# A change to a kernel

A Trainium2 kernel in Tile for eight cores. Each change is traced through the code before it is run; then its result is given, and at the end why.

## The inputs

From the reference program:

~~~python
D_MODEL = 1024
BATCH = 1
SEQ = 256
DEPTH = 2
RET_HEADS = 4
RET_DK = 64
RET_DV = 128
FOX_HEADS = 4
FOX_DH = 64
MEM_HEADS = 4
MEM_DH = 64
MEM_LEN = 256
D_MIX = RET_HEADS * RET_DV + FOX_HEADS * FOX_DH + MEM_HEADS * MEM_DH
RET_CHUNK = 128
Q_BLOCK = 128
D_FF = 2752
N_EXPERTS = 8
TOP_K = 2
ROPE_BASE = 10000.0
EPS = 1e-6
N_DENSE = (DEPTH + 1) // 2
N_MOE = DEPTH // 2
IN_SPLIT = (RET_HEADS * RET_DK, RET_HEADS * RET_DK, RET_HEADS * RET_DV, RET_HEADS * RET_DV,
            FOX_HEADS * FOX_DH, FOX_HEADS * FOX_DH, FOX_HEADS * FOX_DH, FOX_HEADS,
            MEM_HEADS * MEM_DH)
IN_COLS = sum(IN_SPLIT)
kernel_name = "hybrid_retention_fox_memory_moe_trunk"
_drawn_inputs = setup_float32
def setup_float32(seed: int = 0) -> dict:
    key = jax.random.key(0)
    ks = jax.random.split(key, 22)
    f32 = jnp.float32
    def w(k, shape, fan_in):
        return jax.random.normal(k, shape, f32) * (fan_in ** -0.5)
    def gain(k, shape):
        return 1.0 + 0.02 * jax.random.normal(k, shape, f32)
    return {
        "x": jax.random.normal(ks[0], (BATCH, SEQ, D_MODEL), f32),
        "mem": jax.random.normal(ks[1], (BATCH, MEM_LEN, D_MODEL), f32),
        "attn_norm_g": gain(ks[2], (DEPTH, D_MODEL)),
        "w_in": w(ks[3], (DEPTH, D_MODEL, IN_COLS), D_MODEL),
        "forget_bias": jax.random.uniform(ks[4], (DEPTH, FOX_HEADS), f32, minval=1.0, maxval=3.0),
        "fox_q_norm_g": gain(ks[5], (DEPTH, FOX_DH)),
        "fox_k_norm_g": gain(ks[6], (DEPTH, FOX_DH)),
        "mem_q_norm_g": gain(ks[7], (DEPTH, MEM_DH)),
        "mem_k_norm_g": gain(ks[8], (DEPTH, MEM_DH)),
        "mem_norm_g": gain(ks[9], (DEPTH, D_MODEL)),
        "w_mem_kv": w(ks[10], (DEPTH, D_MODEL, 2 * MEM_HEADS * MEM_DH), D_MODEL),
        "out_norm_g": gain(ks[11], (DEPTH, D_MIX)),
        "w_out": w(ks[12], (DEPTH, D_MIX, D_MODEL), D_MIX),
        "ffn_norm_g": gain(ks[13], (DEPTH, D_MODEL)),
        "dense_w_gate": w(ks[14], (N_DENSE, D_MODEL, D_FF), D_MODEL),
        "dense_w_up": w(ks[15], (N_DENSE, D_MODEL, D_FF), D_MODEL),
        "dense_w_down": w(ks[16], (N_DENSE, D_FF, D_MODEL), D_FF),
        "router_w": w(ks[17], (N_MOE, D_MODEL, N_EXPERTS), D_MODEL),
        "expert_w_gate": w(ks[18], (N_MOE, N_EXPERTS, D_MODEL, D_FF), D_MODEL),
        "expert_w_up": w(ks[19], (N_MOE, N_EXPERTS, D_MODEL, D_FF), D_MODEL),
        "expert_w_down": w(ks[20], (N_MOE, N_EXPERTS, D_FF, D_MODEL), D_FF),
    }
def setup_float32(seed=0):
    import zlib
    import numpy as np
    out = dict(_drawn_inputs(seed))
    spreads = {}
    factors = {'fox_k_norm_g': 4.857, 'mem_k_norm_g': 2.827}
    for name, (base, spread) in spreads.items():
        noise = np.random.default_rng([zlib.crc32(name.encode()), seed]).standard_normal(out[name].shape)
        drawn = base * np.exp(spread * noise) if base else spread * noise
        out[name] = __import__('jax').numpy.asarray(drawn.astype(out[name].dtype))
    for name, factor in factors.items():
        out[name] = (out[name] * factor).astype(out[name].dtype)
    return out
def setup_inputs():
    return {k: jnp.asarray(v).astype(jnp.bfloat16) for k, v in setup_float32(0).items()}
~~~

## The kernel

This version passes the check below.

~~~python
import math
import ml_dtypes
import numpy as np
import concourse.bass as bass
from concourse import mybir
ALL = ("core_a", "core_b", "hbm")
F32 = mybir.dt.float32
BF = mybir.dt.bfloat16
F16 = mybir.dt.float16
U32 = mybir.dt.uint32
AF = mybir.ActivationFunctionType
ALU = mybir.AluOpType
AX = mybir.AxisListType
EPS = 1e-6
P = 128
DFF = 2752
FS = DFF // 8
def input_shard_spec():
    return {
        "w_out": (None, None, ALL),
        "ffn_norm_g": (None, ALL),
        "dense_w_gate": (None, None, ALL),
        "dense_w_up": (None, None, ALL),
        "dense_w_down": (None, ALL, None),
        "expert_w_gate": (None, ALL, None, None),
        "expert_w_up": (None, ALL, None, None),
        "expert_w_down": (None, ALL, None, None),
    }
def _tables():
    f32 = np.zeros((8, P, 1024), np.float32)
    bf = np.zeros((8, P, 256 + 512 + 128 + 128 + 8), np.float32)
    half = 32
    inv = 10000.0 ** (-np.arange(half, dtype=np.float64) / half)
    for c in range(8):
        h, b = c // 2, c % 2
        lg = math.log(1.0 - 2.0 ** (-5.0 - h))
        q = b * P + np.arange(P)
        for blk in range(2):
            k = blk * P + np.arange(P)
            d = q[None, :] - k[:, None]
            f32[c, :, blk * P:(blk + 1) * P] = np.where(d >= 0, np.exp(lg * np.maximum(d, 0)), 0.0) / 8.0
        for off, pos in ((256, np.arange(256)), (768, q)):
            n = len(pos)
            ang = inv[:, None] * pos[None, :]
            f32[c, 0:32, off:off + n] = np.cos(ang)
            f32[c, 32:64, off:off + n] = np.cos(ang)
            f32[c, 0:32, off + n:off + 2 * n] = np.sin(ang)
            f32[c, 32:64, off + n:off + 2 * n] = -np.sin(ang)
        kk = np.arange(256)
        bf[c, :, 0:256] = np.where(kk[None, :] <= q[:, None], 0.0, -1e30)
        for jb in range(2):
            j = jb * P + np.arange(P)
            bf[c, :, 256 + jb * 256:512 + jb * 256] = (j[:, None] <= kk[None, :])
        bf[c, :, 768:896] = np.eye(P)
        bd = np.zeros((P, P))
        bd[:64, :64] = 1
        bd[64:, 64:] = 1
        bf[c, :, 896:1024] = bd
        bf[c, :, 1024] = c
    return f32, bf.astype(ml_dtypes.bfloat16)
def kernel(tc, ins, outs):
    nc = tc.nc
    pe, act, dve, pool = nc.tensor, nc.scalar, nc.vector, nc.gpsimd
    pid = nc.partition_id()
    hd = pid // 2
    b128 = (pid % 2) * P
    f32t, bft = _tables()
    ft_d = nc.inline_tensor(f32t, name="tabf")
    bt_d = nc.inline_tensor(bft, name="tabb")
    with tc.sbuf_pool(name="w", bufs=1) as wp, tc.sbuf_pool(name="s", bufs=1) as sp, \
            tc.sbuf_pool(name="t", bufs=2) as tp, \
            tc.sbuf_pool(name="u", bufs=1) as up, tc.sbuf_pool(name="a", bufs=1) as ap, tc.psum_pool(name="ps", bufs=8) as pp:
        cnt = [0]
        scope = ["g"]
        uoff = [10272 + 2048]
        aoff = [0]
        uid = [0]
        def U(shape, dt=BF, off=None):
            uid[0] += 1
            n = int(np.prod(shape[1:])) * (4 if dt == F32 else 2)
            o = uoff[0] if off is None else off
            if off is None:
                uoff[0] += (n + 31) // 32 * 32
            return up.tile(shape, dt, name=f"u{uid[0]}", offset=o)
        def enter(name, off=0):
            scope[0] = name
            cnt[0] = 0
            aoff[0] = off
        def W(shape, dt=BF, name=None):
            uid[0] += 1
            return wp.tile(shape, dt, name=name or f"w{uid[0]}")
        def S(shape, dt=F32):
            cnt[0] += 1
            if scope[0] == "g":
                return sp.tile(shape, dt, name=f"{scope[0]}{cnt[0]}")
            n = int(np.prod(shape[1:])) * (4 if dt in (F32, U32) else 2)
            o = aoff[0]
            aoff[0] += (n + 31) // 32 * 32
            return ap.tile(shape, dt, name=f"{scope[0]}{cnt[0]}", offset=o)
        def T(shape, dt=F32, tag="t"):
            return tp.tile(shape, dt, name=tag, bufs=1 if tag in ("junk", "fln", "nln", "mln", "mf", "xln", "oln") else 2)
        def PS(shape=None, dt=F32):
            return pp.tile(shape or [P, 512], dt, name="ps")
        x = ins["x"]
        xrow = U([P, 2, 1024])
        act.dma_start(out=xrow[:], in_=x[0].rearrange("(b p) d -> p b d", p=P))
        ft = W([P, 1024], F32)
        bt = W([P, 1032])
        act.dma_start(out=bt[:], in_=bt_d[bass.ds(pid, 1)].rearrange("o p n -> p (o n)"))
        vecA = W([8, P])
        pool.dma_start(out=vecA[:], in_=ins["attn_norm_g"][0].rearrange("(k p) -> k p", p=P))
        xsl = W([P, 2, P])
        pool.dma_start(out=xsl[:], in_=x[0][:, bass.ds(pid * P, P)].rearrange("(b p) d -> p b d", p=P))
        NV = 16 + 2 + 1 + 2 + 2 + 4
        vec = W([NV, P])
        V_MEM, V_FFN, V_ATT1, V_OR, V_OX, V_A, V_B = 0, 16, 18, 19, 21, 23, 25
        for l in range(2):
            pool.dma_start(out=vec[V_OR + l:V_OR + l + 1, :], in_=ins["out_norm_g"][l:l + 1, bass.ds(hd * P, P)])
            pool.dma_start(out=vec[V_OX + l:V_OX + l + 1, 0:64], in_=ins["out_norm_g"][l:l + 1, bass.ds(hd * 64 + 512, 64)])
            pool.dma_start(out=vec[V_OX + l:V_OX + l + 1, 64:128], in_=ins["out_norm_g"][l:l + 1, bass.ds(hd * 64 + 768, 64)])
        pool.dma_start(out=vec[V_A:V_A + 2, 0:64], in_=ins["mem_q_norm_g"][:, :])
        pool.dma_start(out=vec[V_A:V_A + 2, 64:128], in_=ins["fox_q_norm_g"][:, :])
        pool.dma_start(out=vec[V_B:V_B + 2, 0:64], in_=ins["mem_k_norm_g"][:, :])
        pool.dma_start(out=vec[V_B:V_B + 2, 64:128], in_=ins["fox_k_norm_g"][:, :])
        pool.dma_start(out=vec[V_MEM:V_MEM + 16, :], in_=ins["mem_norm_g"].rearrange("l (k p) -> (l k) p", p=P))
        pool.dma_start(out=vec[V_FFN:V_FFN + 2, :], in_=ins["ffn_norm_g"][:, :])
        pool.dma_start(out=vec[V_ATT1:V_ATT1 + 1, :], in_=ins["attn_norm_g"][1:2, bass.ds(pid * P, P)])
        fbr = W([1, 2])
        for l in range(2):
            pool.dma_start(out=fbr[0:1, l:l + 1], in_=ins["forget_bias"][l:l + 1, bass.ds(hd, 1)])
        act.dma_start(out=ft[:], in_=ft_d[bass.ds(pid, 1)].rearrange("o p n -> p (o n)"))
        wa, wv, wmem, wo = [], [], [], []
        def load_win(l):
            a = U([P, 8, 448], off=0)
            v = U([P, 8, 193], off=7168)
            src = ins["w_in"][l]
            def ld(dst, off, n):
                nc.sync.dma_start(out=dst, in_=src[:, bass.ds(off, n)].rearrange("(k p) c -> p k c", p=P))
            ld(a[:, :, 0:64], hd * 64 + 256, 64)
            ld(a[:, :, 64:128], hd * 64 + 1792, 64)
            ld(a[:, :, 128:192], hd * 64, 64)
            ld(a[:, :, 192:256], hd * 64 + 1536, 64)
            ld(a[:, :, 256:320], hd * 64 + 2308, 64)
            ld(v[:, :, 0:128], hd * 128 + 512, 128)
            ld(v[:, :, 128:192], hd * 64 + 2048, 64)
            ld(v[:, :, 192:193], hd + 2304, 1)
            ld(a[:, :, 320:448], hd * 128 + 1024, 128)
            wa.append(a)
            wv.append(v)
        memrow = U([P, 2, 1024])
        def load_wmem(l):
            m = W([P, 8, 128])
            src = ins["w_mem_kv"][l]
            for o in range(2):
                nc.sync.dma_start(out=m[:, :, o * 64:o * 64 + 64],
                                  in_=src[:, bass.ds(hd * 64 + o * 256, 64)].rearrange("(k p) c -> p k c", p=P))
            wmem.append(m)
        def load_wo(l):
            o = U([P, 8, P], off=10272)
            nc.sync.dma_start(out=o[:, 0:4, :], in_=ins["w_out"][l, 0:512].rearrange("(k p) d -> p k d", p=P))
            for i in range(2):
                nc.sync.dma_start(out=o[i * 64:i * 64 + 64, 4:8, :],
                                  in_=ins["w_out"][l, 512 + i * 256:768 + i * 256].rearrange("(k p) d -> p k d", p=64))
            wo.append(o)
        load_win(0)
        nc.sync.dma_start(out=memrow[:], in_=ins["mem"][0].rearrange("(b p) d -> p b d", p=P))
        load_wmem(0)
        load_wo(0)
        dg, du, dd = U([P, 8, FS]), U([P, 8, FS]), U([P, 3, 1024])
        nc.sync.dma_start(out=dg[:], in_=ins["dense_w_gate"][0].rearrange("(k p) f -> p k f", p=P))
        nc.sync.dma_start(out=du[:], in_=ins["dense_w_up"][0].rearrange("(k p) f -> p k f", p=P))
        nc.sync.dma_start(out=dd[:, 0:2, :], in_=ins["dense_w_down"][0, 0:256].rearrange("(k p) d -> p k d", p=P))
        nc.sync.dma_start(out=dd[0:88, 2, :], in_=ins["dense_w_down"][0, 256:344])
        rw = W([P, 8, 9])
        nc.sync.dma_start(out=rw[:, :, 0:8], in_=ins["router_w"][0].rearrange("(k p) e -> p k e", p=P))
        nc.sync.dma_start(out=rw[:, :, 8:9], in_=ins["router_w"][0][:, bass.ds(pid, 1)].rearrange("(k p) e -> p k e", p=P))
        eg, eu = W([P, 8, DFF]), W([P, 8, DFF])
        load_wmem(1)
        for k in range(0, 8, 2):
            for dst, nm in ((eg, "expert_w_gate"), (eu, "expert_w_up")):
                nc.sync.dma_start(out=dst[:, k:k + 2, :], in_=ins[nm][0, 0, k * P:(k + 2) * P].rearrange("(k p) f -> p k f", p=P))
        ident, bdiag = bt[:, 768:896], bt[:, 896:1024]
        onesf = W([P, P], F32)
        dve.memset(onesf[:], 1.0)
        onesb = W([P, P])
        dve.memset(onesb[:], 1.0)
        identf = W([P, P], F32)
        identh = W([P, P], F16)
        dve.tensor_copy(identh[:], ident)
        act.preload_act_table_set("natural_log_exp_and_others")
        dve.tensor_copy(identf[:], ident)
        def mm(out, lhsT, rhs, start=True, stop=True):
            pe.matmul(out, lhsT=lhsT, rhs=rhs, start=start, stop=stop)
        def rsqrt(out, in_, scale, bias, tag):
            act.activation(out, in_, AF.Ln, scale=scale, bias=bias)
            act.activation(out, out, AF.Exp, scale=-0.5)
        epsc = W([P, 1], F32)
        dve.memset(epsc[:], EPS)
        ybuf = [S([P, 8, 2, P], F16)] * 2
        xbuf = [S([P, 8, 256], F16) for _ in range(2)]
        xbuf.append(xbuf[0])
        pbuf = [S([8, 256], F32) for _ in range(3)]
        rsbuf = [S([P, 8, 256], F16)] * 2
        fin = ybuf[0][:].bitcast(BF)
        shared = [t[:] for t in ybuf[:1] + xbuf[:2] + pbuf + rsbuf[:1]]
        groups = [list(range(8))]
        with tc.collective(replica_groups=groups, shared_outs=shared, sems=11) as cc:
            sems = iter(cc.sems)
            def gather(dst, src, pat):
                s = next(sems)
                inc = cc.remote_dma_broadcast_einops(dst, src, remote_sem=s, repeat=pat)
                cc.wait_inc(s, inc, acquire=[dst])
            def a2a(dst, src):
                s = next(sems)
                inc = cc.remote_dma_broadcast_einops(dst, src, remote_sem=s, rearrange="R p S f -> S p R f")
                cc.wait_inc(s, inc, acquire=[dst])
            pv = PS([P, 8], BF)
            pe.transpose(pv[:], vecA[:], ident[0:8, 0:8])
            gA = S([P, 8])
            dve.tensor_copy(gA[:], pv[:])
            ssq = S([P, 2])
            junk = T([P, 1024], BF, tag="junk")
            act.activation(junk[:], xrow[:, 0, :], AF.Square, accum_out=ssq[:, 0:1])
            junk = T([P, 1024], BF, tag="junk")
            act.activation(junk[:], xrow[:, 1, :], AF.Square, accum_out=ssq[:, 1:2])
            part0 = S([1, 256])
            pr = PS()
            for b in range(2):
                mm(pr[0:1, b * P:(b + 1) * P], ssq[:, b:b + 1], identf[:])
            dve.tensor_copy(part0[:], pr[0:1, 0:256])
            xg0 = U([P, 8, 256], F16)
            for k2 in range(2):
                pt = PS([P, 4, 2, P], BF)
                for k in range(4):
                    for b in range(2):
                        pe.transpose(pt[:, k, b, :], xrow[:, b, (k2 * 4 + k) * P:(k2 * 4 + k + 1) * P], ident)
                for k in range(4):
                    kk = k2 * 4 + k
                    if k % 2 == 0:
                        act.activation(xg0[:, kk, :], pt[:, k].rearrange("p b t -> p (b t)"), AF.Copy, scale=gA[:, kk:kk + 1])
                    else:
                        dve.tensor_scalar(xg0[:, kk, :], pt[:, k].rearrange("p b t -> p (b t)"), gA[:, kk:kk + 1], None, ALU.mult)
            pv2 = PS([P, 64], BF)
            pe.transpose(pv2[:, 0:NV], vec[:], ident[0:NV, 0:NV])
            vc = S([P, NV])
            dve.tensor_copy(vc[:], pv2[:, 0:NV])
            gg = S([P, 2])
            dve.scalar_tensor_tensor(gg[:], vc[:, V_A:V_A + 2], 0.125, vc[:, V_B:V_B + 2], ALU.mult, ALU.mult)
            fbf = S([1, 2])
            dve.tensor_copy(fbf[:], fbr[:])
            pfb = PS()
            mm(pfb[:, 0:2], onesf[0:1, :], fbf[:])
            fb = S([P, 2])
            dve.tensor_copy(fb[:], pfb[:, 0:2])
            px = PS([P, 2, P], BF)
            for b in range(2):
                pe.transpose(px[:, b, :], xsl[:, b, :], ident)
            xres = S([P, 256])
            dve.tensor_copy(xres[:], px[:].rearrange("p b t -> p (b t)"))
            memg = [U([P, 8, 256], F16), U([P, 8, 256], F16, off=12320)]
            mssq = S([P, 2])
            for b in range(2):
                junk = T([P, 1024], BF, tag="junk")
                act.activation(junk[:], memrow[:, b, :], AF.Square, accum_out=mssq[:, b:b + 1])
            rmem = S([P, 2])
            rsqrt(rmem[:], mssq[:], 1.0 / 1024, epsc[:], "rm")
            pr = PS()
            for b in range(2):
                mb = T([P, 64], F32, tag="mb")
                dve.tensor_scalar(mb[:], onesf[:, 0:64], mssq[:, b:b + 1], None, ALU.mult)
                mm(pr[0:64, b * P:(b + 1) * P], mb[:], identf[:])
            epsm = S([64, 256], BF)
            dve.tensor_scalar(epsm[:], pr[0:64, 0:256], EPS / 16, 64 * EPS * EPS, ALU.mult, ALU.add)
            for k2 in range(2):
                pt = PS([P, 4, 2, P], BF)
                for k in range(4):
                    for b in range(2):
                        pe.transpose(pt[:, k, b, :], memrow[:, b, (k2 * 4 + k) * P:(k2 * 4 + k + 1) * P], ident)
                for l in range(2):
                    for k in range(4):
                        kk = k2 * 4 + k
                        g = vc[:, V_MEM + l * 8 + kk:V_MEM + l * 8 + kk + 1]
                        if (k + l) % 2 == 0:
                            act.activation(memg[l][:, kk, :], pt[:, k].rearrange("p b t -> p (b t)"), AF.Copy, scale=g)
                        else:
                            dve.tensor_scalar(memg[l][:, kk, :], pt[:, k].rearrange("p b t -> p (b t)"), g, None, ALU.mult)
            def mem_kv(l):
                enter(f"kv{l}", 24576)
                pk = PS()
                for k in range(8):
                    mm(pk[0:64, 0:256], wmem[l][:, k, 0:64], memg[l][:, k, :], k == 0, k == 7)
                sq = T([64, 256], BF, tag="msq")
                act.activation(sq[:], pk[0:64, 0:256], AF.Square)
                pn = PS()
                mm(pn[0:64, 0:256], onesb[0:64, 0:64], sq[:], True, False)
                mm(pn[0:64, 0:256], ident[0:64, 0:64], epsm[:], False, True)
                f = T([64, 256], F32, tag="mf")
                rsqrt(f[:], pn[0:64, 0:256], 1.0 / 64, 0.0, "mln")
                mk = W([64, 256], F16)
                dve.tensor_tensor(mk[:], pk[0:64, 0:256], f[:], ALU.mult)
                pvv = PS([P, 2, 64])
                for b in range(2):
                    for k in range(8):
                        mm(pvv[:, b, :], memg[l][:, k, b * P:(b + 1) * P], wmem[l][:, k, 64:128], k == 0, k == 7)
                mv = W([P, 2, 64], F16)
                for b in range(2):
                    dve.tensor_scalar(mv[:, b, :], pvv[:, b, :], rmem[:, b:b + 1], None, ALU.mult)
                return mk, mv
            def norms(part, K):
                pr = PS()
                mm(pr[:, 0:256], onesf[0:K, :], part[0:K, :])
                mm(pr[:, 256:384], onesf[0:K, :], part[0:K, bass.ds(b128, P)])
                for b in range(2):
                    mm(pr[:, 384 + b:385 + b], part[0:K, b * P:(b + 1) * P], onesf[0:K, 0:1])
                R = S([P, 386])
                rsqrt(R[:], pr[:, 0:386], 1.0 / 1024, epsc[:], "nln")
                ev = S([P, 384], BF)
                dve.tensor_scalar(ev[:], pr[:, 0:384], EPS / 16, 64 * EPS * EPS, ALU.mult, ALU.add)
                return R, ev
            def attention(l, xg, part, K, mk, mv):
                enter("att")
                R, ev = norms(part, K)
                a, v = wa[l], wv[l]
                qs = bass.ds(b128, P)
                pk = PS()
                for k in range(8):
                    mm(pk[:, 0:256], a[:, k, 0:128], xg[:, k, :], k == 0, k == 7)
                pq = PS()
                for k in range(8):
                    mm(pq[:, 0:128], a[:, k, 128:256], xg[:, k, qs], k == 0, k == 7)
                pm = PS()
                for k in range(8):
                    mm(pm[0:64, 0:128], a[:, k, 256:320], xg[:, k, qs], k == 0, k == 7)
                pvv = PS([P, 2, 256])
                for b in range(2):
                    for k in range(8):
                        mm(pvv[:, b, 0:193], xg[:, k, b * P:(b + 1) * P], v[:, k, :], k == 0, k == 7)
                pg = PS()
                for k in range(8):
                    mm(pg[:, 0:128], a[:, k, 320:448], xg[:, k, qs], k == 0, k == 7)
                sqk = S([P, 256], BF)
                act.activation(sqk[:], pk[:, 0:256], AF.Square)
                sqq = S([P, 128], BF)
                act.activation(sqq[:], pq[:, 0:128], AF.Square)
                sqm = S([64, 128], BF)
                act.activation(sqm[:], pm[0:64, 0:128], AF.Square)
                pn = PS()
                mm(pn[:, 0:256], bdiag, sqk[:], True, False)
                mm(pn[:, 0:256], ident, ev[:, 0:256], False, True)
                mm(pn[:, 256:384], bdiag, sqq[:], True, False)
                mm(pn[:, 256:384], ident, ev[:, 256:384], False, True)
                mm(pn[0:64, 384:512], onesb[0:64, 0:64], sqm[:], True, False)
                mm(pn[0:64, 384:512], ident[0:64, 0:64], ev[0:64, 256:384], False, True)
                f = S([P, 384])
                rsqrt(f[:], pn[:, 0:384], 1.0 / 64, 0.0, "fln")
                fm = S([64, 128])
                rsqrt(fm[:], pn[0:64, 384:512], 1.0 / 64, 0.0, "fmln")
                fkT = S([P, 256], F16)
                dve.tensor_tensor(fkT[64:128, :], pk[64:128, 0:256], f[64:128, 0:256], ALU.mult)
                fqT = S([P, 128], F16)
                dve.scalar_tensor_tensor(fqT[64:128, :], pq[64:128, 0:128], gg[64:128, l:l + 1], f[64:128, 256:384], ALU.mult, ALU.mult)
                mqT = S([64, 128], F16)
                dve.scalar_tensor_tensor(mqT[:], pm[0:64, 0:128], gg[0:64, l:l + 1], fm[:], ALU.mult, ALU.mult)
                z = S([P, 2])
                dve.scalar_tensor_tensor(z[:], pvv[:, :, 192], 1.0, R[:, 384:386], ALU.mult, ALU.mult)
                dve.tensor_scalar(z[:], z[:], fb[:, l:l + 1], None, ALU.add)
                nz = S([P, 2])
                dve.tensor_scalar(nz[:], z[:], -1.0, None, ALU.mult)
                az = S([P, 2])
                dve.tensor_tensor(az[:], z[:], nz[:], ALU.max)
                ez = S([P, 2])
                act.activation(ez[:], az[:], AF.Exp, scale=-1.0)
                lz = S([P, 2])
                act.activation(lz[:], ez[:], AF.Ln, bias=1.0)
                nl = S([P, 2])
                dve.scalar_tensor_tensor(nl[:], nz[:], 0.0, lz[:], ALU.max, ALU.add)
                nlh = S([P, 2, 2], F16)
                dve.tensor_copy(nlh[:, 0, :], nl[:])
                dve.tensor_tensor(nlh[:, 1, :], nl[:], nlh[:, 0, :], ALU.subtract)
                nlf = S([P, 4])
                dve.tensor_copy(nlf[:], nlh[:].rearrange("p a b -> p (a b)"))
                nb = S([P, 4, P], F16)
                for i in range(4):
                    dve.tensor_scalar(nb[:, i, :], onesb[:], nlf[:, i:i + 1], None, ALU.mult)
                vs = S([P, 2, 192], F16)
                for b in range(2):
                    act.activation(vs[:, b, :], pvv[:, b, 0:192], AF.Copy, scale=R[:, 384 + b:385 + b])
                pS = PS()
                pS2 = PS()
                mm(pS2[:, 0:256], mqT[:], mk[:])
                mm(pS[:, 0:256], ident, bt[:, 0:256], True, False)
                for i in range(4):
                    mm(pS[:, 0:256], nb[:, i, :], bt[:, 256 + (i % 2) * 256:512 + (i % 2) * 256], False, False)
                mm(pS[:, 0:256], fqT[64:128, :], fkT[64:128, :], False, True)
                nm = S([P, 2])
                dve.tensor_reduce(nm[:, 1:2], pS2[:, 0:256], AX.X, ALU.max, negate=True)
                dve.tensor_reduce(nm[:, 0:1], pS[:, 0:256], AX.X, ALU.max, negate=True)
                pr_ = S([P, 2, 256], F16)
                for i, ps_ in ((1, pS2), (0, pS)):
                    act.activation(pr_[:, i, :], ps_[:, 0:256], AF.Exp, bias=nm[:, i:i + 1])
                ck, sk, cq, sq_ = S([64, 256]), S([64, 256]), S([64, 128]), S([64, 128])
                pool.tensor_tensor(ck[:], ft[0:64, 256:512], R[0:64, 0:256], ALU.mult)
                pool.tensor_tensor(sk[:], ft[0:64, 512:768], R[0:64, 0:256], ALU.mult)
                pool.tensor_tensor(cq[:], ft[0:64, 768:896], R[0:64, 256:384], ALU.mult)
                pool.tensor_tensor(sq_[:], ft[0:64, 896:1024], R[0:64, 256:384], ALU.mult)
                def rope(ps, n, c, s):
                    t1, t2 = S([64, n]), S([64, n])
                    o = S([64, n], F16)
                    dve.tensor_tensor(t1[:], ps[0:64, 0:n], c[:], ALU.mult)
                    dve.tensor_tensor(t2[0:32, :], ps[32:64, 0:n], s[32:64, :], ALU.mult)
                    dve.tensor_tensor(t2[32:64, :], ps[0:32, 0:n], s[0:32, :], ALU.mult)
                    dve.tensor_tensor(o[:], t1[:], t2[:], ALU.add)
                    return o
                rk = rope(pk, 256, ck, sk)
                rq = rope(pq, 128, cq, sq_)
                pR = PS()
                for b in range(2):
                    mm(pR[:, b * P:(b + 1) * P], rk[:, b * P:(b + 1) * P], rq[:])
                pret = S([P, 256], F16)
                dve.tensor_tensor(pret[:], pR[:, 0:256], ft[:, 0:256], ALU.mult)
                pT = PS([P, 4, P], F16)
                for i in range(4):
                    pe.transpose(pT[:, i, :], pr_[:, i // 2, (i % 2) * P:(i % 2 + 1) * P], identh[:])
                prT = S([P, 4, P], F16)
                dve.tensor_copy(prT[:], pT[:])
                po = PS()
                for b in range(2):
                    mm(po[:, 0:128], vs[:, b, 0:128], pret[:, b * P:(b + 1) * P], b == 0, b == 1)
                px = PS()
                for b in range(2):
                    mm(px[0:64, 0:128], vs[:, b, 128:192], prT[:, b, :], b == 0, b == 1)
                for b in range(2):
                    mm(px[64:128, 0:128], mv[:, b, :], prT[:, 2 + b, :], b == 0, b == 1)
                for b in range(2):
                    mm(px[0:64, 128:256], onesb[:, 0:64], prT[:, b, :], b == 0, b == 1)
                for b in range(2):
                    mm(px[64:128, 128:256], onesb[:, 0:64], prT[:, 2 + b, :], b == 0, b == 1)
                gz = S([P, 128])
                dve.tensor_tensor(gz[:], pg[:, 0:128], R[:, 256:384], ALU.mult)
                ge = S([P, 128])
                act.activation(ge[:], gz[:], AF.Exp, scale=-1.0)
                dve.tensor_scalar(ge[:], ge[:], 1.0, None, ALU.add)
                gr = S([P, 128])
                dve.reciprocal(gr[:], ge[:])
                gs = S([P, 128])
                dve.scalar_tensor_tensor(gs[:], gz[:], vc[:, V_OR + l:V_OR + l + 1], gr[:], ALU.mult, ALU.mult)
                sqo = S([P, 2, 128], BF)
                act.activation(sqo[:, 0, :], po[:, 0:128], AF.Square)
                pno = PS()
                mm(pno[:, 0:128], onesb[:], sqo[:, 0, :])
                ro = S([P, 128])
                rsqrt(ro[:], pno[:, 0:128], 1.0 / 128, epsc[:], "oln")
                go = S([P, 128])
                dve.tensor_tensor(go[:], ro[:], gs[:], ALU.mult)
                mine = S([P, 2, 128], F16)
                dve.tensor_tensor(mine[:, 0, :], po[:, 0:128], go[:], ALU.mult)
                act.activation(sqo[:, 1, :], px[:, 0:128], AF.Square)
                lsq = S([P, 128], BF)
                act.activation(lsq[:], px[:, 128:256], AF.Square, scale=math.sqrt(64 * EPS))
                pnx = PS()
                mm(pnx[:, 0:128], bdiag, sqo[:, 1, :], True, False)
                mm(pnx[:, 0:128], ident, lsq[:], False, True)
                rx = S([P, 128])
                rsqrt(rx[:], pnx[:, 0:128], 1.0 / 64, 0.0, "xln")
                dve.scalar_tensor_tensor(mine[:, 1, :], px[:, 0:128], vc[:, V_OX + l:V_OX + l + 1], rx[:], ALU.mult, ALU.mult)
                return mine
            def push_x(i, ps, xres, gcol):
                enter(f"px", 24576)
                rg = S([P, 256])
                pool.tensor_scalar(rg[:], xres[:], gcol, None, ALU.mult)
                xg = S([P, 256], F16)
                dve.scalar_tensor_tensor(xg[:], ps, gcol, rg[:], ALU.mult, ALU.add)
                gather(xbuf[i][:], xg[:], "R p f -> S p R f")
                xn = W([P, 256], F32)
                dve.tensor_tensor(xn[:], ps, xres[:], ALU.add)
                sq = S([P, 256], BF)
                act.activation(sq[:], xn[:], AF.Square)
                pp_ = PS()
                mm(pp_[0:1, 0:256], onesb[:, 0:1], sq[:])
                pt = S([1, 256])
                act.activation(pt[:], pp_[0:1, 0:256], AF.Copy)
                gather(pbuf[i][:], pt[:], "R p f -> S (R p) f")
                return xn
            def out_proj(l, mine):
                gather(ybuf[l][:], mine[:], "R p a f -> S p R a f")
                ps = PS()
                o = ps[:, 0:256].rearrange("p (b t) -> p b t", b=2)
                yb = ybuf[l]
                for h in range(4):
                    mm(o, wo[l][:, h, :], yb[:, 2 * h:2 * h + 2, 0, :], h == 0, False)
                    mm(o, wo[l][:, 4 + h, :], yb[:, 2 * h:2 * h + 2, 1, :], False, h == 3)
                return ps[:, 0:256]
            def ffn(i, xg, wg, wu, wd, F, R, R2):
                enter(f"f{i}", 4096 if i else 0)
                nt = (F + P - 1) // P
                aT = S([P, nt, 256], F16)
                act.preload_act_table_set("silu_and_others")
                for t in range(nt):
                    n = min(P, F - t * P)
                    pg = PS([P, 2, 256])
                    for j, w in enumerate((wg, wu)):
                        for k in range(8):
                            mm(pg[0:n, j, :], w[:, k, t * P:t * P + n], xg[:, k, :], k == 0, k == 7)
                    g1 = T([P, 256], F32, tag="g1")
                    dve.tensor_tensor(g1[0:n], pg[0:n, 0, :], R[0:n], ALU.mult)
                    s1 = g1
                    act.activation(s1[0:n], g1[0:n], AF.Silu)
                    u1 = T([P, 256], F32, tag="u1")
                    dve.tensor_tensor(u1[0:n], pg[0:n, 1, :], R2[0:n], ALU.mult)
                    dve.tensor_tensor(aT[0:n, t, :], s1[0:n], u1[0:n], ALU.mult)
                act.preload_act_table_set("natural_log_exp_and_others")
                m8 = S([P, 8, 256], F16)
                for m2 in range(4):
                    pd = PS([P, 2, 256])
                    for j in range(2):
                        for t in range(nt):
                            n = min(P, F - t * P)
                            mm(pd[:, j, :], wd[t][0:n, (m2 * 2 + j) * P:(m2 * 2 + j + 1) * P], aT[0:n, t, :], t == 0, t == nt - 1)
                    if m2 % 2 == 0:
                        act.activation(m8[:, m2 * 2:m2 * 2 + 2, :], pd[:], AF.Copy)
                    else:
                        dve.tensor_copy(m8[:, m2 * 2:m2 * 2 + 2, :], pd[:])
                a2a(rsbuf[i][:], m8[:])
                ps = PS()
                for r in range(8):
                    mm(ps[:, 0:256], ident, rsbuf[i][:, r, :], r == 0, r == 7)
                return ps[:, 0:256]
            enter("z")
            mk0, mv0 = mem_kv(0)
            mine = attention(0, xg0, part0, 1, mk0, mv0)
            ps = out_proj(0, mine)
            xres = push_x(0, ps, xres, vc[:, V_FFN:V_FFN + 1])
            mk1, mv1 = mem_kv(1)
            enter("fn", 22528)
            R, _ = norms(pbuf[0], 8)
            ps = ffn(0, xbuf[0], dg, du, [dd[:, t, :] for t in range(3)], FS, R[:, 0:256], R[:, 0:256])
            xres = push_x(1, ps, xres, vc[:, V_ATT1:V_ATT1 + 1])
            load_win(1)
            load_wo(1)
            mine = attention(1, xbuf[1], pbuf[1], 8, mk1, mv1)
            ps = out_proj(1, mine)
            xres = push_x(2, ps, xres, vc[:, V_FFN + 1:V_FFN + 2])
            enter("fn", 22528)
            R, _ = norms(pbuf[2], 8)
            ed = [None] * 22
            for i in range(22):
                t = (i + 6) % 22
                e = U([P, 1024], off=t * 2048)
                n = min(P, DFF - t * P)
                nc.sync.dma_start(out=e[0:n, :], in_=ins["expert_w_down"][0, 0, t * P:t * P + n])
                ed[t] = e[:]
            enter("mo")
            pl = PS([P, 2, 16])
            for b in range(2):
                for k in range(8):
                    mm(pl[:, b, 0:9], xbuf[2][:, k, b * P:(b + 1) * P], rw[:, k, :], k == 0, k == 7)
            lg = S([P, 2, 16])
            mx = S([P, 2, 8])
            ix = S([P, 2, 8], U32)
            for b in range(2):
                dve.tensor_scalar(lg[:, b, 0:9], pl[:, b, 0:9], R[:, 384 + b:385 + b], None, ALU.mult)
                dve.max_with_indices(mx[:, b, :], ix[:, b, :], lg[:, b, 0:8])
            ixf = S([P, 2, 2])
            dve.tensor_copy(ixf[:], ix[:, :, 0:2])
            pidc = S([P, 1])
            dve.tensor_copy(pidc[:], bt[:, 1024:1025])
            eq = S([P, 2, 2])
            dve.tensor_scalar(eq[:], ixf[:], pidc[:], None, ALU.is_equal)
            sel = S([P, 2])
            dve.tensor_tensor(sel[:], eq[:, :, 0], eq[:, :, 1], ALU.add)
            dl = S([P, 2, 2])
            dve.tensor_tensor(dl[:, :, 0], lg[:, :, 8], mx[:, :, 0], ALU.subtract)
            dve.tensor_tensor(dl[:, :, 1], mx[:, :, 1], mx[:, :, 0], ALU.subtract)
            dve.tensor_scalar(dl[:], dl[:], 0.0, None, ALU.min)
            el = S([P, 2, 2])
            act.activation(el[:], dl[:], AF.Exp)
            den = S([P, 2])
            dve.tensor_scalar(den[:], el[:, :, 1], 1.0, None, ALU.add)
            dve.reciprocal(den[:], den[:])
            wc = S([P, 2])
            dve.tensor_tensor(wc[:], el[:, :, 0], den[:], ALU.mult)
            dve.tensor_tensor(wc[:], wc[:], sel[:], ALU.mult)
            pw = PS()
            for b in range(2):
                wb = S([P, P])
                dve.tensor_scalar(wb[:], onesf[:], wc[:, b:b + 1], None, ALU.mult)
                mm(pw[:, b * P:(b + 1) * P], wb[:], identf[:])
            R2 = S([P, 256])
            dve.tensor_tensor(R2[:], pw[:, 0:256], R[:, 0:256], ALU.mult)
            ps = ffn(1, xbuf[2], eg, eu, ed, DFF, R[:, 0:256], R2[:])
            xn = S([P, 256])
            dve.tensor_tensor(xn[:], ps, xres[:], ALU.add)
            pf = PS()
            for b in range(2):
                pe.transpose(pf[:, b * P:(b + 1) * P], xn[:, b * P:(b + 1) * P], identf[:])
            fo = S([P, 2, P], BF)
            dve.tensor_copy(fo[:], pf[:, 0:256].rearrange("p (b d) -> p b d", b=2))
            gather(fin, fo[:], "R p b d -> S p R b d")
            for b in range(2):
                eng = nc.sync if b == 0 else act
                eng.dma_start(out=outs[0][0, b * P:(b + 1) * P].rearrange("p (r d) -> p r d", r=8), in_=fin[:, :, b, :])
~~~

## The check

Each version is built for the chip and then run in the instruction-level simulator with its race detector on. The run must end, and the outputs must be finite and agree with the reference within bounds. A version can fail by a data race, a semaphore race, a deadlock, NaN or inf, wrong values, a read of memory that it has not written, or a refusal by the build. The simulator fills memory that was never written with NaN and refuses most reads of bytes that still belong to an earlier tile. Tile gives a tile its slot at its first write; tiles of one tag take their slots in the order in which the code first writes them, while other ready work may be reordered; a deadlock over slots is found when the kernel is built.

## Change 1, to the kernel above

~~~diff
--- before.py
+++ after.py
@@ -18,7 +18,6 @@
 def input_shard_spec():
     return {
         "w_out": (None, None, ALL),
-        "ffn_norm_g": (None, ALL),
         "dense_w_gate": (None, None, ALL),
         "dense_w_up": (None, None, ALL),
         "dense_w_down": (None, ALL, None),
@@ -28,7 +27,7 @@
     }
 def _tables():
     f32 = np.zeros((8, P, 1024), np.float32)
-    bf = np.zeros((8, P, 256 + 512 + 128 + 128 + 8), np.float32)
+    bf = np.zeros((8, P, 256 + 512 + 128 + 128 + 8 + 256), np.float32)
     half = 32
     inv = 10000.0 ** (-np.arange(half, dtype=np.float64) / half)
     for c in range(8):
@@ -57,6 +56,7 @@
         bd[64:, 64:] = 1
         bf[c, :, 896:1024] = bd
         bf[c, :, 1024] = c
+        bf[c, :, 1032:1288] = 1 + np.arange(256)
     return f32, bf.astype(ml_dtypes.bfloat16)
 def kernel(tc, ins, outs):
     nc = tc.nc
@@ -89,13 +89,14 @@
         def W(shape, dt=BF, name=None):
             uid[0] += 1
             return wp.tile(shape, dt, name=name or f"w{uid[0]}")
-        def S(shape, dt=F32):
+        def S(shape, dt=F32, off=None):
             cnt[0] += 1
             if scope[0] == "g":
                 return sp.tile(shape, dt, name=f"{scope[0]}{cnt[0]}")
             n = int(np.prod(shape[1:])) * (4 if dt in (F32, U32) else 2)
-            o = aoff[0]
-            aoff[0] += (n + 31) // 32 * 32
+            o = aoff[0] if off is None else off
+            if off is None:
+                aoff[0] += (n + 31) // 32 * 32
             return ap.tile(shape, dt, name=f"{scope[0]}{cnt[0]}", offset=o)
         def T(shape, dt=F32, tag="t"):
             return tp.tile(shape, dt, name=tag, bufs=1 if tag in ("junk", "fln", "nln", "mln", "mf", "xln", "oln") else 2)
@@ -105,7 +106,7 @@
         xrow = U([P, 2, 1024])
         act.dma_start(out=xrow[:], in_=x[0].rearrange("(b p) d -> p b d", p=P))
         ft = W([P, 1024], F32)
-        bt = W([P, 1032])
+        bt = W([P, 1288])
         act.dma_start(out=bt[:], in_=bt_d[bass.ds(pid, 1)].rearrange("o p n -> p (o n)"))
         vecA = W([8, P])
         pool.dma_start(out=vecA[:], in_=ins["attn_norm_g"][0].rearrange("(k p) -> k p", p=P))
@@ -123,7 +124,7 @@
         pool.dma_start(out=vec[V_B:V_B + 2, 0:64], in_=ins["mem_k_norm_g"][:, :])
         pool.dma_start(out=vec[V_B:V_B + 2, 64:128], in_=ins["fox_k_norm_g"][:, :])
         pool.dma_start(out=vec[V_MEM:V_MEM + 16, :], in_=ins["mem_norm_g"].rearrange("l (k p) -> (l k) p", p=P))
-        pool.dma_start(out=vec[V_FFN:V_FFN + 2, :], in_=ins["ffn_norm_g"][:, :])
+        pool.dma_start(out=vec[V_FFN:V_FFN + 2, :], in_=ins["ffn_norm_g"][:, bass.ds(pid * P, P)])
         pool.dma_start(out=vec[V_ATT1:V_ATT1 + 1, :], in_=ins["attn_norm_g"][1:2, bass.ds(pid * P, P)])
         fbr = W([1, 2])
         for l in range(2):
@@ -171,14 +172,17 @@
         nc.sync.dma_start(out=du[:], in_=ins["dense_w_up"][0].rearrange("(k p) f -> p k f", p=P))
         nc.sync.dma_start(out=dd[:, 0:2, :], in_=ins["dense_w_down"][0, 0:256].rearrange("(k p) d -> p k d", p=P))
         nc.sync.dma_start(out=dd[0:88, 2, :], in_=ins["dense_w_down"][0, 256:344])
-        rw = W([P, 8, 9])
-        nc.sync.dma_start(out=rw[:, :, 0:8], in_=ins["router_w"][0].rearrange("(k p) e -> p k e", p=P))
-        nc.sync.dma_start(out=rw[:, :, 8:9], in_=ins["router_w"][0][:, bass.ds(pid, 1)].rearrange("(k p) e -> p k e", p=P))
-        eg, eu = W([P, 8, DFF]), W([P, 8, DFF])
+        rw = W([P, 8])
+        nc.sync.dma_start(out=rw[:], in_=ins["router_w"][0][bass.ds(pid * P, P)])
+        vecM = W([8, P])
+        nc.sync.dma_start(out=vecM[:], in_=ins["ffn_norm_g"][1].rearrange("(k p) -> k p", p=P))
+        eg, eu = W([P, 8, 22 * P]), W([P, 8, 22 * P])
         load_wmem(1)
+        for dst in (eg, eu):
+            pool.memset(dst[:, :, DFF:22 * P], 0.0)
         for k in range(0, 8, 2):
             for dst, nm in ((eg, "expert_w_gate"), (eu, "expert_w_up")):
-                nc.sync.dma_start(out=dst[:, k:k + 2, :], in_=ins[nm][0, 0, k * P:(k + 2) * P].rearrange("(k p) f -> p k f", p=P))
+                nc.sync.dma_start(out=dst[:, k:k + 2, 0:DFF], in_=ins[nm][0, 0, k * P:(k + 2) * P].rearrange("(k p) f -> p k f", p=P))
         ident, bdiag = bt[:, 768:896], bt[:, 896:1024]
         onesf = W([P, P], F32)
         dve.memset(onesf[:], 1.0)
@@ -197,12 +201,13 @@
         epsc = W([P, 1], F32)
         dve.memset(epsc[:], EPS)
         ybuf = [S([P, 8, 2, P], F16)] * 2
-        xbuf = [S([P, 8, 256], F16) for _ in range(2)]
+        xbuf = [S([P, 8, 256], F16)] * 2
         xbuf.append(xbuf[0])
-        pbuf = [S([8, 256], F32) for _ in range(3)]
+        lbuf = S([P, 8, 18], F32)
+        pbuf = [S([8, 256], F32) for _ in range(2)]
         rsbuf = [S([P, 8, 256], F16)] * 2
         fin = ybuf[0][:].bitcast(BF)
-        shared = [t[:] for t in ybuf[:1] + xbuf[:2] + pbuf + rsbuf[:1]]
+        shared = [t[:] for t in ybuf[:1] + xbuf[:1] + pbuf[:2] + [lbuf] + rsbuf[:1]]
         groups = [list(range(8))]
         with tc.collective(replica_groups=groups, shared_outs=shared, sems=11) as cc:
             sems = iter(cc.sems)
@@ -537,64 +542,173 @@
             xres = push_x(1, ps, xres, vc[:, V_ATT1:V_ATT1 + 1])
             load_win(1)
             load_wo(1)
-            mine = attention(1, xbuf[1], pbuf[1], 8, mk1, mv1)
-            ps = out_proj(1, mine)
-            xres = push_x(2, ps, xres, vc[:, V_FFN + 1:V_FFN + 2])
-            enter("fn", 22528)
-            R, _ = norms(pbuf[2], 8)
             ed = [None] * 22
             for i in range(22):
                 t = (i + 6) % 22
                 e = U([P, 1024], off=t * 2048)
+                if t == 21:
+                    pool.memset(e[64:128, :], 0.0)
                 n = min(P, DFF - t * P)
                 nc.sync.dma_start(out=e[0:n, :], in_=ins["expert_w_down"][0, 0, t * P:t * P + n])
                 ed[t] = e[:]
+            enter("l1")
+            rwg = W([P, 8], F32)
+            dve.tensor_scalar(rwg[:], rw[:], vc[:, V_FFN + 1:V_FFN + 2], None, ALU.mult)
+            pidc = W([P, 1], F32)
+            dve.tensor_copy(pidc[:], bt[:, 1024:1025])
+            pv = PS([P, 8], BF)
+            pe.transpose(pv[:], vecM[:], ident[0:8, 0:8])
+            gM = W([P, 8], F32)
+            dve.tensor_copy(gM[:], pv[:])
+            px = PS()
+            for b in range(2):
+                pe.transpose(px[:, b * P:(b + 1) * P], xres[:, b * P:(b + 1) * P], identf[:])
+            moe_x = W([P, 2, P], F32)
+            dve.tensor_copy(moe_x[:], px[:, 0:256].rearrange("p (b d) -> p b d", b=2))
+            mine = attention(1, xbuf[1], pbuf[1], 8, mk1, mv1)
+            gather(ybuf[1][:], mine[:], "R p a f -> S p R a f")
+            xrow1 = moe_x
+            yb = ybuf[1]
+            pr = PS([P, 2, P])
+            for b in range(2):
+                for h in range(4):
+                    mm(pr[:, b, :], yb[:, 2 * h + b, 0, :], wo[1][:, h, :], h == 0, False)
+                    mm(pr[:, b, :], yb[:, 2 * h + b, 1, :], wo[1][:, 4 + h, :], False, h == 3)
+            pt = PS()
+            o = pt[:, 0:256].rearrange("p (b t) -> p b t", b=2)
+            for h in range(4):
+                mm(o, wo[1][:, h, :], yb[:, 2 * h:2 * h + 2, 0, :], h == 0, False)
+                mm(o, wo[1][:, 4 + h, :], yb[:, 2 * h:2 * h + 2, 1, :], False, h == 3)
+            xout = W([P, 2, P], F32)
+            dve.tensor_tensor(xout[:], pr[:], xrow1[:], ALU.add)
+            xr = S([P, 2, P], F16)
+            act.activation(xr[:], xout[:], AF.Copy)
+            gather(xbuf[2][:], xr[:].rearrange("p b d -> p (b d)"), "R p f -> S p R f")
+            xT = S([P, 256])
+            dve.tensor_tensor(xT[:], pt[:, 0:256], xres[:], ALU.add)
+            lp = S([P, 2, 9])
+            pl = PS([P, 2, 8])
+            for b in range(2):
+                mm(pl[:, b, :], xT[:, b * P:(b + 1) * P], rwg[:])
+                jk = S([P, P], BF)
+                act.activation(jk[:], xout[:, b, :], AF.Square, accum_out=lp[:, b, 8:9])
+            dve.tensor_copy(lp[:, :, 0:8], pl[:])
+            gather(lbuf[:], lp[:].rearrange("p b f -> p (b f)"), "R p f -> S p R f")
             enter("mo")
-            pl = PS([P, 2, 16])
-            for b in range(2):
-                for k in range(8):
-                    mm(pl[:, b, 0:9], xbuf[2][:, k, b * P:(b + 1) * P], rw[:, k, :], k == 0, k == 7)
-            lg = S([P, 2, 16])
+            xall = xbuf[2][:].rearrange("p r (b d) -> p r b d", b=2)
+            ls = S([P, 2, 9])
+            dve.tensor_reduce(ls[:].rearrange("p b f -> p (b f)"), lbuf[:].rearrange("p r f -> p f r"), AX.X, ALU.add)
+            rr = S([P, 2])
+            rsqrt(rr[:], ls[:, :, 8], 1.0 / 1024, epsc[:], "rr")
             mx = S([P, 2, 8])
             ix = S([P, 2, 8], U32)
             for b in range(2):
-                dve.tensor_scalar(lg[:, b, 0:9], pl[:, b, 0:9], R[:, 384 + b:385 + b], None, ALU.mult)
-                dve.max_with_indices(mx[:, b, :], ix[:, b, :], lg[:, b, 0:8])
-            ixf = S([P, 2, 2])
-            dve.tensor_copy(ixf[:], ix[:, :, 0:2])
-            pidc = S([P, 1])
-            dve.tensor_copy(pidc[:], bt[:, 1024:1025])
+                dve.max_with_indices(mx[:, b, :], ix[:, b, :], ls[:, b, 0:8])
             eq = S([P, 2, 2])
-            dve.tensor_scalar(eq[:], ixf[:], pidc[:], None, ALU.is_equal)
-            sel = S([P, 2])
+            dve.tensor_scalar(eq[:], ix[:, :, 0:2], pidc[:], None, ALU.is_equal)
+            sel = S([P, 2], BF)
             dve.tensor_tensor(sel[:], eq[:, :, 0], eq[:, :, 1], ALU.add)
-            dl = S([P, 2, 2])
-            dve.tensor_tensor(dl[:, :, 0], lg[:, :, 8], mx[:, :, 0], ALU.subtract)
-            dve.tensor_tensor(dl[:, :, 1], mx[:, :, 1], mx[:, :, 0], ALU.subtract)
-            dve.tensor_scalar(dl[:], dl[:], 0.0, None, ALU.min)
-            el = S([P, 2, 2])
-            act.activation(el[:], dl[:], AF.Exp)
-            den = S([P, 2])
-            dve.tensor_scalar(den[:], el[:, :, 1], 1.0, None, ALU.add)
-            dve.reciprocal(den[:], den[:])
+            pc = PS([P, 4])
+            tri = bt[:, 256:768].rearrange("p (j k) -> p j k", j=2)
+            mm(pc[:, 0:1], tri[:, 0, 0:P], sel[:, 0:1])
+            mm(pc[:, 1:2], tri[:, 0, P:256], sel[:, 0:1], True, False)
+            mm(pc[:, 1:2], tri[:, 1, P:256], sel[:, 1:2], False, True)
+            mm(pc[:, 2:3], onesb[:], sel[:, 0:1], True, False)
+            mm(pc[:, 2:3], onesb[:], sel[:, 1:2], False, True)
+            ne = S([P, 1], mybir.dt.int32)
+            dve.tensor_scalar(ne[:], pc[:, 2:3], 1.0, None, ALU.max)
+            regs = {}
+            for eng in (pe, act, dve):
+                n = eng.value_load(ne[0:1, 0:1], min_val=1, max_val=256)
+                regs[eng] = eng.shape_register(0)
+                eng.move_shape([regs[eng]], [[(1, n)]])
+            def dyn(eng, a):
+                return a.shape_from_register(regs[eng])
+            pos = S([P, 2])
+            dve.tensor_tensor(pos[:], pc[:, 0:2], sel[:], ALU.mult)
+            Pr = S([P, 2, 256], BF)
+            for b in range(2):
+                dve.tensor_scalar(Pr[:, b, :], bt[:, 1032:1288], pos[:, b:b + 1], rr[:, b:b + 1], ALU.is_equal, ALU.mult)
+            yT = S([P, 8, 256], F16)
+            pool.memset(yT[:], 0.0)
+            hgo = aoff[0]
+            hg = S([P, 8, 256], BF)
+            for k2 in range(4):
+                ph = PS([P, 2, 256])
+                for j in range(2):
+                    k = k2 * 2 + j
+                    for b in range(2):
+                        mm(dyn(pe, ph[:, j, :]), xall[:, k, b, :], dyn(pe, Pr[:, b, :]), b == 0, b == 1)
+                    if j == 0:
+                        act.activation(dyn(act, hg[:, k, :]), dyn(act, ph[:, j, :]), AF.Copy, scale=gM[:, k:k + 1])
+                    else:
+                        dve.tensor_scalar(dyn(dve, hg[:, k, :]), dyn(dve, ph[:, j, :]), gM[:, k:k + 1], None, ALU.mult)
+            act.preload_act_table_set("silu_and_others")
+            dl = S([P, 2])
+            dve.tensor_tensor(dl[:], mx[:, :, 1], mx[:, :, 0], ALU.subtract)
+            dve.tensor_tensor(dl[:], dl[:], rr[:], ALU.mult)
+            wt = S([P, 2, 2])
+            act.activation(wt[:, :, 0], dl[:], AF.Sigmoid, scale=-1.0)
+            act.activation(wt[:, :, 1], dl[:], AF.Sigmoid)
+            dve.tensor_tensor(wt[:], wt[:], eq[:], ALU.mult)
             wc = S([P, 2])
-            dve.tensor_tensor(wc[:], el[:, :, 0], den[:], ALU.mult)
-            dve.tensor_tensor(wc[:], wc[:], sel[:], ALU.mult)
-            pw = PS()
-            for b in range(2):
-                wb = S([P, P])
-                dve.tensor_scalar(wb[:], onesf[:], wc[:, b:b + 1], None, ALU.mult)
-                mm(pw[:, b * P:(b + 1) * P], wb[:], identf[:])
-            R2 = S([P, 256])
-            dve.tensor_tensor(R2[:], pw[:, 0:256], R[:, 0:256], ALU.mult)
-            ps = ffn(1, xbuf[2], eg, eu, ed, DFF, R[:, 0:256], R2[:])
-            xn = S([P, 256])
-            dve.tensor_tensor(xn[:], ps, xres[:], ALU.add)
-            pf = PS()
-            for b in range(2):
-                pe.transpose(pf[:, b * P:(b + 1) * P], xn[:, b * P:(b + 1) * P], identf[:])
+            dve.tensor_tensor(wc[:], wt[:, :, 0], wt[:, :, 1], ALU.add)
+            Pw = S([P, 2, 256], F16)
+            for b in range(2):
+                dve.tensor_scalar(Pw[:, b, :], bt[:, 1032:1288], pos[:, b:b + 1], wc[:, b:b + 1], ALU.is_equal, ALU.mult)
+            PwT = S([P, 2, 256], F16)
+            aT = S([P, 22, 256], BF)
+            for t2 in range(11):
+                pg, pu = PS([P, 2, 256]), PS([P, 2, 256])
+                for j in range(2):
+                    t = t2 * 2 + j
+                    for ps, w in ((pg, eg), (pu, eu)):
+                        for k in range(8):
+                            mm(dyn(pe, ps[:, j, :]), w[:, k, t * P:(t + 1) * P], dyn(pe, hg[:, k, :]), k == 0, k == 7)
+                s1 = T([P, 2, 256], F16, tag="s2")
+                act.activation(s1[:], pg[:], AF.Silu)
+                dve.tensor_tensor(aT[:, 2 * t2:2 * t2 + 2, :], s1[:], pu[:], ALU.mult)
+                if t2 == 1:
+                    pw = PS([P, 2, 256], F16)
+                    for sb in range(2):
+                        for b in range(2):
+                            pe.transpose(pw[:, sb, b * P:(b + 1) * P], Pw[:, b, sb * P:(sb + 1) * P], identh[:])
+                    act.activation(PwT[:], pw[:], AF.Copy)
+            yr = S([P, 2, 1024], F16)
+            for h in range(2):
+                pT = PS([P, 4, P], F16), PS([P, 4, P], F16)
+                for m2 in range(2):
+                    pd = PS([P, 2, 256])
+                    for j in range(2):
+                        m = h * 4 + m2 * 2 + j
+                        for t in range(22):
+                            mm(dyn(pe, pd[:, j, :]), ed[t][:, m * P:(m + 1) * P], dyn(pe, aT[:, t, :]), t == 0, t == 21)
+                        if j == 0:
+                            act.activation(dyn(act, yT[:, m, :]), dyn(act, pd[:, j, :]), AF.Copy)
+                        else:
+                            dve.tensor_copy(dyn(dve, yT[:, m, :]), dyn(dve, pd[:, j, :]))
+                    for j in range(2):
+                        m = m2 * 2 + j
+                        for sb in range(2):
+                            pe.transpose(pT[sb][:, m, :], yT[:, h * 4 + m, sb * P:(sb + 1) * P], identh[:])
+                act.activation(yr[:, 0, h * 512:(h + 1) * 512], pT[0][:].rearrange("p m d -> p (m d)"), AF.Copy)
+                dve.tensor_copy(yr[:, 1, h * 512:(h + 1) * 512], pT[1][:].rearrange("p m d -> p (m d)"))
+            m8 = S([P, 8, 2, P], F16, off=hgo)
+            for h in range(2):
+                for b in range(2):
+                    po = PS()
+                    for sb in range(2):
+                        mm(po[:], PwT[:, sb, b * P:(b + 1) * P], yr[:, sb, h * 512:(h + 1) * 512], sb == 0, sb == 1)
+                    if b == 0:
+                        act.activation(m8[:, h * 4:h * 4 + 4, b, :], po[:].rearrange("p (m d) -> p m d", m=4), AF.Copy)
+                    else:
+                        dve.tensor_copy(m8[:, h * 4:h * 4 + 4, b, :], po[:].rearrange("p (m d) -> p m d", m=4))
+            a2a(rsbuf[1][:], m8[:].rearrange("p s b d -> p s (b d)"))
+            ps = PS([P, 2, P])
+            for r in range(8):
+                mm(ps[:].rearrange("p b d -> p (b d)"), ident, rsbuf[1][:, r, :], r == 0, r == 7)
             fo = S([P, 2, P], BF)
-            dve.tensor_copy(fo[:], pf[:, 0:256].rearrange("p (b d) -> p b d", b=2))
+            dve.tensor_tensor(fo[:], ps[:], xout[:], ALU.add)
             gather(fin, fo[:], "R p b d -> S p R b d")
             for b in range(2):
                 eng = nc.sync if b == 0 else act
~~~

### Trace

1. Hunks in order.
- `ffn_norm_g` becomes unsharded, and its load takes `bass.ds(pid * P, P)`.
- The table and `bt` grow to 1288 columns, with 1..256 in 1032:1288.
- `S` gains `off`.
- `rw` becomes this core's 128 router rows. `vecM` is new.
- `eg`/`eu` are padded to 2816 columns, with the pad zeroed on `pool`.
- `xbuf` becomes one buffer, `lbuf` is new, and `pbuf` has two entries.
- The `ed` loads move ahead of `attention(1)`, and `e[64:128]` of t=21 is zeroed.
- Layer 1 projects both token-major and feature-major, then gathers `xbuf[2]` and `lbuf`.
- The expert is computed on compacted tokens, with run-time widths from shape registers on PE, ACT and DVE.
- Results are scattered back, exchanged by `a2a` and summed with `xout`.

2. Norm gains and tables. `ins["ffn_norm_g"][:, bass.ds(pid * P, P)]` picks the same 128 columns that the shard held. `vecM` is row 1 as [8,128], transposed into `gM`. Integers 1..256 are exact in bf16. All these bytes are written before use.

3. Does a shared `xbuf` let a peer overwrite data still being read? `ffn(0)` reads `xbuf[0]`. `push_x(1)` on a peer follows that peer's receipt of every core's `a2a`, and each `m8` sent there follows all gate and up matmuls of its core. `gather(xbuf[2][:], ...)` follows the `ybuf[1]` gather, and `mine` depends on every projection that reads `xbuf[1]`. `fin` over `ybuf` follows the last `a2a`, behind `lbuf`, which needs `pt` and `pr`. Each reuse has an exchange in between.

4. Semaphores, `sems=11`: out_proj(0) 1, push_x(0) 2, a2a 1, push_x(1) 2, then `ybuf[1]`, `xbuf[2]`, `lbuf`, `a2a` and `fin` 5. The total is 11, each used once.

5. Space, bytes per partition.
- `up`: 12320 + 4096 + 4096 + 5504 + 5504 + 6144 + 4096 + 4096 = 45856.
- `w`: 90112 for `eg`/`eu` plus 19424 for the rest, 109536.
- `s`: buffers 4096+4096+576+2048+4096, small tiles 2912, giving 17824.
- `t`: 2048+512+1024+1024+2048+2048+2048 = 10752, `s2` included.
- `ap`: `mo` reaches 384, `Pr` 1408, `yT` 5504, `hg` 9600, then 9696, `Pw` 10720, `PwT` 11744, `aT` 23008, `yr` 27104, `fo` 27616. The `px` scope already reaches 27648.
- Sum 211616 against about 212,800 (the Trainium skill on SBUF gives about 208 KiB usable). It fits by about 1,200.

6. Do the earlier `ed` writes deadlock with layer 1's weights? `ed[6]` covers 12288..14336 and `wo[1]` ends at 12320; t=0..5 cover `wa[1]` and `wv[1]`. These tiles wait for the release of weights read in `attention(1)` and by `pr`/`pt`. None of that work needs an `ed` tile, and no later `U` tile is made. The weights' DMAs are written earlier in the code, so no cycle appears.

7. Routing. `rwg` and `xT` are both F32. `ls` sums eight ranks; column 8 is the square sum from `accum_out`. `pos` is rank times `sel`, 0 where unselected, so it matches none of 1..256. `pc[:,1:2]` sums block 0 in full plus the triangular part of block 1. Groups in that bank run one after another in distinct columns, so a later start clears only finished groups. `ne` is clamped to at least 1. Its offset arithmetic counts 2 bytes, but the 32-byte rounding covers 4.

8. Gather and scatter shapes. `xall[:, k, b, :]` is [token, d] and `Pr[:, b, :]` is [token, slot], giving [d, slot]. `hg` is written by `dyn` for n columns and read by `dyn`. Padded gate columns give zero in partitions 64..127 of the last `aT` block, and matching `ed[21]` rows are zero. `m8` at `hgo` needs 4096 bytes, exactly the size of `hg`, and is written after the expert's last use of it.

9. Who writes all columns that are read without `dyn`? `yT` is memset, so its full transposes read written bytes. For the gate, `mm(dyn(pe, ps[:, j, :]), ..., dyn(pe, hg[:, k, :]), ...)` writes columns 0..n-1 of each half of `pg` and `pu`. Then `act.activation(s1[:], pg[:], AF.Silu)` reads all 256 columns of both halves, and the `tensor_tensor` reads all of `pu[:]`.

10. Run it with numbers. There are 256 tokens with 2 of 8 experts each, so 512 places over 8 cores average n=64. For n=64 at t2=0, `pg[:, 0, 64:256]` and `pg[:, 1, 64:256]` get no write in this tile. No memset covers `pg` or `pu`. At t2=5 and t2=10 the tile is again a fresh "ps" slot with the same holes. Could every core have n=256? That would total 2048 places against 512, so some core must have holes.

11. What do those columns hold? The eight banks have served earlier tiles such as `ph`, `pc` and the attention tiles, so the columns hold an earlier tile's bytes or were never written. The results land in `aT` columns from n up, which `dyn(pe, aT[:, t, :])` never reads, so the output arithmetic is sound. The check, however, refuses the read itself where bytes still belong to an earlier tile. The only escape is a simulator that counts a register-shaped write as covering its full static extent; no printed line shows that.

12. The remainder. `pT` is filled by four transposes per tile before it is read. `PwT` comes from full `Pw` writes. `yr` and `m8` are fully written, and `pd` is read through `dyn`. GpSimd touches only SBUF. These places hold.

13. Weighing. Buffer reuse, semaphores, space and routing hold up. The one fault found is the full-width Silu and multiply over `pg` and `pu`, where only n columns are written. It is met at t2=0 on any core with fewer than 256 tokens, on every schedule. The forecast is a refused read of stale or unwritten PSUM, with reservation about how run-time shapes are booked.

Verdict before the run: it reads memory that it has not written, or goes out of bounds (chance of passing: 41 in 100).

### Result

The version read memory that it had not written, or went out of bounds.

~~~text
concourse.bass_interp.WorkerFailure: Worker process crashed during simulation: 1 (exit code 1), 2 (exit code 1), 3 (exit code 1), 4 (exit code 1), 5 (exit code 1), 6 (exit code 1), 7 (exit code 1), 8 (exit code 1)
Worker 1 raised RuntimeError: Attempt to read data for psum tensor ps_1210 (id: 69) accessed memory that's potentially conflicting with
- ps_716 (line 104, id: 38)
- ps_848 (line 104, id: 46)
- ps_1055 (line 104, 
~~~

## Trying a fix

Steps 9 to 11 found this fault: `ps_1210` (id 69) is likely `pg` at t2=0, the 69th `PS` tile counted from one, and `ps_716`, `ps_848` and `ps_1055` are earlier tiles, all made at line 104. The list is cut after them. Only n columns of PSUM may be read.

~~~diff
--- before.py
+++ after.py
@@ -667,6 +667,11 @@
                             mm(dyn(pe, ps[:, j, :]), w[:, k, t * P:(t + 1) * P], dyn(pe, hg[:, k, :]), k == 0, k == 7)
                 s1 = T([P, 2, 256], F16, tag="s2")
-                act.activation(s1[:], pg[:], AF.Silu)
-                dve.tensor_tensor(aT[:, 2 * t2:2 * t2 + 2, :], s1[:], pu[:], ALU.mult)
+                u1 = T([P, 2, 256], F16, tag="u1")
+                pool.memset(s1[:], 0.0)
+                pool.memset(u1[:], 0.0)
+                for j in range(2):
+                    act.activation(dyn(act, s1[:, j, :]), dyn(act, pg[:, j, :]), AF.Silu)
+                    dve.tensor_copy(dyn(dve, u1[:, j, :]), dyn(dve, pu[:, j, :]))
+                dve.tensor_tensor(aT[:, 2 * t2:2 * t2 + 2, :], s1[:], u1[:], ALU.mult)
                 if t2 == 1:
                     pw = PS([P, 2, 256], F16)
~~~

PSUM is now read for the n written columns only, in the form `ph` and `pd` use. The fixed-width product reads two SBUF tiles zeroed beforehand, so its tail is finite. `u1` reuses the two 1024-byte slots of its tag, so the space total of 211616 stays, and no semaphore is added. The up half gains one F16 rounding, small beside the BF rounding of `aT`. A hidden fault in the routing, scatter or last exchanges remains possible, since none has run. Chance of passing: 77 in 100.

The patched version passed the check.

The run confirms that dynamic reads of `pg` and `pu`, with zeroed `s1` and `u1`, cure the refused read; it was not run on a chip. The patch gives up one full-width Silu per pair for two, and adds memsets, copies and an F16 rounding. "Only n columns of PSUM may be read" is too strict: filling all columns first would also serve. "none has run" is false for the part of the routing that `hg` needs before the gate matmuls.

## Why change 1 failed

The check decides the case: it refuses most reads of bytes that still belong to an earlier tile, the full-width Silu and multiply among them. A register-shaped write claims only its n columns. Before the change, each gate and up matmul took `xg[:, k, :]` and wrote all 256 columns, and the readers were cut to `0:n` partitions. By the code only the checker objects: stale values reach only `aT` columns from n up, which `dyn(pe, aT[:, t, :])` leaves out. A chip was not run.

The trace in hindsight. The forecast was right. Steps 9 and 10 decided it and hold: register-shaped writes of n columns against static reads of `pg[:]` and `pu[:]`, with 512 places over eight cores.

Step 11 left one guess open, a simulator that counts a register-shaped write "as covering its full static extent". The refusal and the patched version's pass speak against it. That pass, with the other lines unchanged, also bears out steps 3, 4 and 6 for the simulator. Recounted: 211616 bytes with about 1,200 spare, 11 semaphores, and `m8` equal to `hg` at 4096 bytes. The trace named no second fault.

To carry over. When matmul widths become run-time registers, check that every reader of the same PSUM tile stays within the columns that are written, either by the same shape or by filling the rest first: otherwise a full-width read of a freshly taken tile meets an earlier tile's bytes or bytes never written, even where the results are discarded.
